# Emission timing of the residual-row prefetch in the output-projection phase of the streaming mixer kernel

A Trainium2 kernel in Tile, reviewed for correctness before it was run.

## The reference

~~~python
import jax, jax.numpy as jnp
from jax import lax
import numpy as np
D_MODEL = 1024
BATCH = 1
SEQ = 2048
DEPTH = 1
DEC_BATCH = 8
DEC_SEQ = 16
PAST_LEN = 1024
CHUNK = 64
D_MIX = D_MODEL
D_POOL = D_MIX // 4
D_GMLP = (D_MIX - D_POOL) // 2
D_CONV = D_MIX - D_POOL - D_GMLP
POOL_WINDOWS = (2, 4, 8, 16)
N_POOL_GROUPS = len(POOL_WINDOWS)
POOL_GROUP = D_POOL // N_POOL_GROUPS
POOL_CTX = max(POOL_WINDOWS) - 1
GMLP_CHUNK = 128
GMLP_HEADS = 4
GMLP_HEAD_DIM = D_GMLP // GMLP_HEADS
CONV_WIDTH = 31
CONV_CTX = CONV_WIDTH - 1
COL_SIZES = (D_POOL, D_POOL, D_GMLP, D_GMLP, D_GMLP, D_CONV, D_CONV, D_CONV)
D_IN = sum(COL_SIZES)
SPLITS = tuple(int(s) for s in np.cumsum(COL_SIZES)[:-1])
ALPHA = (2 * DEPTH) ** 0.25
BETA = (8 * DEPTH) ** -0.25
LN_EPS = 1e-5
kernel_name = 'hybrid_pool_gmlp_conformer_stream_step'
def layer_norm(x, g, b):
    xf = x.astype(jnp.float32)
    mu = jnp.mean(xf, axis=-1, keepdims=True)
    xc = xf - mu
    var = jnp.mean(xc * xc, axis=-1, keepdims=True)
    y = xc * lax.rsqrt(var + LN_EPS) * g.astype(jnp.float32) + b.astype(jnp.float32)
    return y.astype(x.dtype)
def pool_mixer(ext, a, pos0, pool_w, pool_scale):
    B, T, _ = a.shape
    cs = jnp.cumsum(ext.astype(jnp.float32), axis=1)
    cs = jnp.pad(cs, ((0, 0), (1, 0), (0, 0)))
    pos = pos0 + jnp.arange(T)
    af = a.astype(jnp.float32)
    diffs = []
    for g, w in enumerate(POOL_WINDOWS):
        sl = slice(g * POOL_GROUP, (g + 1) * POOL_GROUP)
        s = cs[:, POOL_CTX + 1:POOL_CTX + 1 + T, sl] - cs[:, POOL_CTX + 1 - w:POOL_CTX + 1 - w + T, sl]
        cnt = jnp.minimum(w, pos + 1).astype(jnp.float32)
        diffs.append(s / cnt[None, :, None] - af[..., sl])
    d = jnp.stack(diffs, axis=2)
    y = jnp.einsum('btgc,gce->btge', d, pool_w.astype(jnp.float32)).reshape(B, T, D_POOL)
    return (y * pool_scale.astype(jnp.float32)).astype(a.dtype)
def spatial_mix(v, w_s, b_s):
    B, T, _ = v.shape
    nc = -(-T // GMLP_CHUNK)
    pad = nc * GMLP_CHUNK - T
    vp = jnp.pad(v, ((0, 0), (0, pad), (0, 0))).reshape(B, nc, GMLP_CHUNK, GMLP_HEADS, GMLP_HEAD_DIM)
    mask = jnp.tril(jnp.ones((GMLP_CHUNK, GMLP_CHUNK), dtype=bool))
    wm = jnp.where(mask[None], w_s, jnp.zeros_like(w_s))
    z = jnp.einsum('hts,bnshc->bnthc', wm, vp) + jnp.transpose(b_s)[:, :, None]
    return z.reshape(B, nc * GMLP_CHUNK, D_GMLP)[:, :T]
def conformer_tail(ext, conv_w, conv_b, ln_g, ln_b, pw_w, pw_b):
    y = lax.conv_general_dilated(ext, conv_w[:, None, :].astype(ext.dtype), (1,), 'VALID',
                                 dimension_numbers=('NWC', 'WIO', 'NWC'),
                                 feature_group_count=D_CONV) + conv_b
    y = jax.nn.silu(layer_norm(y, ln_g, ln_b))
    return jnp.einsum('btc,ce->bte', y, pw_w) + pw_b
def mixer_layer(x, pool_left, conv_left, pos0, w_in, pool_w, pool_scale, gmlp_ln_g, gmlp_ln_b,
                gmlp_w, gmlp_b, conv_w, conv_b, conv_ln_g, conv_ln_b, conv_pw_w, conv_pw_b,
                w_out, b_out, ln_g, ln_b):
    h = jnp.einsum('btd,de->bte', x, w_in)
    a, g_a, u, v, g_b, c1, c2, g_c = jnp.split(h, SPLITS, axis=-1)
    pool_ext = jnp.concatenate([pool_left.astype(a.dtype), a], axis=1)
    y_a = pool_mixer(pool_ext, a, pos0, pool_w, pool_scale)
    v_n = layer_norm(v, gmlp_ln_g, gmlp_ln_b)
    y_b = u * spatial_mix(v_n, gmlp_w, gmlp_b)
    c = c1 * jax.nn.sigmoid(c2)
    conv_ext = jnp.concatenate([conv_left.astype(c.dtype), c], axis=1)
    y_c = conformer_tail(conv_ext, conv_w, conv_b, conv_ln_g, conv_ln_b, conv_pw_w, conv_pw_b)
    mixed = jnp.concatenate([jax.nn.silu(g_a) * y_a, jax.nn.silu(g_b) * y_b,
                             jax.nn.silu(g_c) * y_c], axis=-1)
    out = jnp.einsum('bte,ed->btd', mixed, w_out) + b_out
    x_new = layer_norm(ALPHA * x + out, ln_g, ln_b)
    return x_new, pool_ext[:, -POOL_CTX:], conv_ext[:, -CONV_CTX:], v_n
def setup_inputs(seed: int = 0) -> dict:
    key = jax.random.key(seed)
    ks = jax.random.split(key, 24)
    f32 = jnp.float32
    nrm = lambda k, s, sc: (jax.random.normal(k, s, f32) * sc)
    return {
        'x_prompt': nrm(ks[0], (BATCH, SEQ, D_MODEL), 1.0),
        'x_sample': nrm(ks[1], (DEC_BATCH, DEC_SEQ, D_MODEL), 1.0),
        'state_pool': nrm(ks[2], (DEPTH, DEC_BATCH, POOL_CTX, D_POOL), 1.0),
        'state_conv': nrm(ks[3], (DEPTH, DEC_BATCH, CONV_CTX, D_CONV), 0.5),
        'w_in': nrm(ks[4], (DEPTH, D_MODEL, D_IN), D_MODEL ** -0.5),
        'pool_w': nrm(ks[5], (DEPTH, N_POOL_GROUPS, POOL_GROUP, POOL_GROUP), POOL_GROUP ** -0.5),
        'pool_scale': 1.0 + nrm(ks[6], (DEPTH, D_POOL), 0.02),
        'gmlp_ln_g': 1.0 + nrm(ks[7], (DEPTH, D_GMLP), 0.02),
        'gmlp_ln_b': nrm(ks[8], (DEPTH, D_GMLP), 0.02),
        'gmlp_w': nrm(ks[9], (DEPTH, GMLP_HEADS, GMLP_CHUNK, GMLP_CHUNK), GMLP_CHUNK ** -0.5),
        'gmlp_b': 1.0 + nrm(ks[10], (DEPTH, GMLP_HEADS, GMLP_CHUNK), 0.02),
        'conv_w': nrm(ks[11], (DEPTH, CONV_WIDTH, D_CONV), CONV_WIDTH ** -0.5),
        'conv_b': nrm(ks[12], (DEPTH, D_CONV), 0.02),
        'conv_ln_g': 1.0 + nrm(ks[13], (DEPTH, D_CONV), 0.02),
        'conv_ln_b': nrm(ks[14], (DEPTH, D_CONV), 0.02),
        'conv_pw_w': nrm(ks[15], (DEPTH, D_CONV, D_CONV), D_CONV ** -0.5),
        'conv_pw_b': nrm(ks[16], (DEPTH, D_CONV), 0.02),
        'w_out': nrm(ks[17], (DEPTH, D_MIX, D_MODEL), BETA * D_MIX ** -0.5),
        'b_out': nrm(ks[18], (DEPTH, D_MODEL), 0.02),
        'ln_g': 1.0 + nrm(ks[19], (DEPTH, D_MODEL), 0.02),
        'ln_b': nrm(ks[20], (DEPTH, D_MODEL), 0.02),
    }
def reference(x_prompt, x_sample, state_pool, state_conv, w_in, pool_w, pool_scale, gmlp_ln_g,
              gmlp_ln_b, gmlp_w, gmlp_b, conv_w, conv_b, conv_ln_g, conv_ln_b, conv_pw_w,
              conv_pw_b, w_out, b_out, ln_g, ln_b):
    Bp = x_prompt.shape[0]
    hp, hs = x_prompt, x_sample
    pool_p, conv_p, pool_s, conv_s, v_s = [], [], [], [], []
    for l in range(DEPTH):
        params = (w_in[l], pool_w[l], pool_scale[l], gmlp_ln_g[l], gmlp_ln_b[l], gmlp_w[l], gmlp_b[l],
                  conv_w[l], conv_b[l], conv_ln_g[l], conv_ln_b[l], conv_pw_w[l], conv_pw_b[l],
                  w_out[l], b_out[l], ln_g[l], ln_b[l])
        zp = jnp.zeros((Bp, POOL_CTX, D_POOL), hp.dtype)
        zc = jnp.zeros((Bp, CONV_CTX, D_CONV), hp.dtype)
        hp, np_pool, np_conv, _ = mixer_layer(hp, zp, zc, 0, *params)
        pool_p.append(np_pool)
        conv_p.append(np_conv)
        hs, ns_pool, ns_conv, ns_v = mixer_layer(hs, state_pool[l], state_conv[l], PAST_LEN, *params)
        pool_s.append(ns_pool)
        conv_s.append(ns_conv)
        v_s.append(ns_v)
    new_pool_prompt = jnp.stack(pool_p)
    new_conv_prompt = jnp.stack(conv_p)
    new_pool_sample = jnp.stack(pool_s)
    new_conv_sample = jnp.stack(conv_s)
    new_gmlp_v_sample = jnp.stack(v_s)
    return (hp, hs, new_pool_prompt, new_conv_prompt, new_pool_sample, new_conv_sample, new_gmlp_v_sample)
_first_inputs = setup_inputs
def setup_inputs(seed=0):
    import zlib
    import numpy as np
    out = dict(_first_inputs(seed))
    spreads = {}
    factors = {'pool_scale': 8.0,
     'gmlp_ln_g': 2.816,
     'gmlp_ln_b': 2.975,
     'gmlp_b': 8.0,
     'conv_b': 8.0,
     'conv_ln_g': 8.0,
     'conv_ln_b': 8.0,
     'conv_pw_b': 8.0,
     'b_out': 3.542,
     'ln_g': 2.834,
     'ln_b': 2.949}
    for name, (base, spread) in spreads.items():
        noise = np.random.default_rng([zlib.crc32(name.encode()), seed]).standard_normal(out[name].shape)
        drawn = base * np.exp(spread * noise) if base else spread * noise
        out[name] = __import__('jax').numpy.asarray(drawn.astype(out[name].dtype))
    for name, factor in factors.items():
        out[name] = (out[name] * factor).astype(out[name].dtype)
    return out
_narrow_inputs = setup_inputs
def setup_inputs(seed=0):
    out = dict(_narrow_inputs(seed))
    wider = {'pool_scale': 6.86,
     'gmlp_ln_g': 3.17,
     'gmlp_ln_b': 3.17,
     'gmlp_b': 4.73,
     'conv_ln_g': 7.03,
     'conv_ln_b': 7.61,
     'conv_pw_b': 5.08,
     'ln_g': 3.18,
     'ln_b': 3.19}
    for name, times in wider.items():
        mean = out[name].mean()
        out[name] = (mean + times * (out[name] - mean)).astype(out[name].dtype)
    return out
_drawn_inputs = setup_inputs
def setup_inputs(seed=0):
    import zlib
    import numpy as np
    out = dict(_drawn_inputs(seed))
    spreads = {}
    factors = {}
    for name, (base, spread) in spreads.items():
        noise = np.random.default_rng([zlib.crc32(name.encode()), seed]).standard_normal(out[name].shape)
        drawn = base * np.exp(spread * noise) if base else spread * noise
        out[name] = __import__('jax').numpy.asarray(drawn.astype(out[name].dtype))
    for name, factor in factors.items():
        out[name] = (out[name] * factor).astype(out[name].dtype)
    return out
~~~

## The kernel before

This version deadlocked:

~~~text
DeadlockException: Deadlock detected!
Tile xr_6101 (needed by I-6102, InstDMACopy from kernel.py::676) is waiting for a slot of tag 'xr' (without tag= or offset=, a tile's tag is its name) of pool 'outp' (bufs=4); all of that tag's slots are held by xr_5812, xr_5814, xr_5816, xr_5818.
Tile tb_c_6369 (needed by I-6370, InstMatmult from kernel.py::384) is waiting for a slot of tag 'tr' of pool 'pst' (bufs=2); all of that tag's slots are held by tp_c_6222, tp_c_6269.
If the tiles on a line above must be live at the same time, raise bufs= for their tag or give some of them another tag.
  line 797, in kernel: with tile.TileContext(nc) as tc:
~~~

~~~python
import heapq
from contextlib import ExitStack
import concourse.bass as bass
import concourse.tile as tile
from concourse import mybir
from concourse._compat import with_exitstack
from concourse.masks import make_identity
F32 = mybir.dt.float32
F32R = mybir.dt.float32r
AF = mybir.ActivationFunctionType
ALU = mybir.AluOpType
D = 1024
P = 128
KT = D // P
SEQ = 2048
NB, TS = 8, 16
NTILE = SEQ // P + 1
POOLC, CONVC = 15, 30
TAPS = 31
ALPHA = 2.0 ** 0.25
EPS = 1e-5
COL = {"a": 0, "ga": 256, "u": 512, "v": 896, "gb": 1280, "c1": 1664, "c2": 2048, "gc": 2432}
GROUPS = [
    [("c2", 0), ("c1", 0), ("c2", 1)],
    [("c1", 1), ("c2", 2), ("c1", 2)],
    [("ga", 0), ("a", 0)],
    [("ga", 1), ("a", 1)],
    [("v", 0), ("v", 1), ("v", 2)],
    [("gb", 0), ("gb", 1), ("gb", 2)],
    [("u", 0), ("u", 1), ("u", 2)],
    [("gc", 0), ("gc", 1), ("gc", 2)],
]
BLOCKS = [list(range(0, 6)), list(range(6, 12)), list(range(12, 17))]
TMAX = 768
TAILQ = 9
RING, STAGE = 6, 4
START = 6.0
WARM = 10
STEP = 3.9
CST = {}
_n = 0
for _name, _w in [("cb", 3), ("clg", 3), ("clb", 3), ("pwb", 3), ("psc", 2), ("bs", 4), ("bss", 4),
                  ("invw", 2), ("mask", 2), ("cnt", 32), ("cw", 3 * TAPS)]:
    CST[_name] = (_n, _n + _w)
    _n += _w
NCST = _n
def splits(total):
    tiles = total // P
    n = -(-tiles // 3)
    out, t = [], 0
    for i in range(n):
        w = -(-(tiles - t) // (n - i))
        out.append((t * P, w * P))
        t += w
    return out
@with_exitstack
def encoder_kernel(ctx: ExitStack, tc: tile.TileContext, a):
    nc = tc.nc
    PS = bass.MemoryType.PSUM
    const = ctx.enter_context(tc.tile_pool(name="const", bufs=1))
    core = ctx.enter_context(tc.tile_pool(name="core", bufs=1))
    psm = ctx.enter_context(tc.tile_pool(name="psm", bufs=6, space=PS))
    pst = ctx.enter_context(tc.tile_pool(name="pst", bufs=2, space=PS))
    dram = ctx.enter_context(tc.tile_pool(name="dram", bufs=1, space=bass.MemoryType.DRAM))
    ctx.enter_context(tc.manual_schedule())
    class Clock:
        pe = START
        dve = 0.0
        seq = 0
    events, fill = [], []
    def after(us, fn):
        Clock.seq += 1
        heapq.heappush(events, (Clock.pe + us, Clock.seq, fn))
    def run_fill():
        while fill and Clock.dve < Clock.pe:
            fill.pop(0)[1]()
    def drain(tag=None):
        while fill and (tag is None or any(t == tag for t, _ in fill)):
            fill.pop(0)[1]()
    def poll(us):
        Clock.pe += us
        while events and events[0][0] <= Clock.pe:
            heapq.heappop(events)[2]()
        run_fill()
    def flush():
        while events:
            heapq.heappop(events)[2]()
    class Vector:
        def __getattr__(self, name):
            fn = getattr(nc.vector, name)
            def call(*args, **kw):
                size = kw["in_"] if name.startswith("bn") else kw["out"] if "out" in kw else args[0]
                n = 1
                for d in size.shape[1:]:
                    n *= d
                over = 0.13 if name == "scalar_tensor_tensor" else 0.07
                Clock.dve += over + n / (1920 if name == "tensor_scalar" else 960)
                return fn(*args, **kw)
            return call
    vec = Vector()
    warm = const.tile([P, 1], F32, name="warm")
    nc.vector.memset(warm, 0.0)
    nc.scalar.activation(out=warm, in_=warm, func=AF.Silu)
    mhalf = const.tile([P, 1], F32, name="mhalf")
    nc.gpsimd.memset(mhalf, -0.5)
    ring = {}
    def split(hi, lo, src, then=None):
        nc.scalar.copy(hi, src)
        def low():
            vec.tensor_tensor(out=lo, in0=src, in1=hi.bitcast(F32), op=ALU.subtract)
            if then is not None:
                then()
        if ring.get("ready"):
            after(1.0, low)
        else:
            low()
    def stage():
        return core.tile([P, TMAX], F32, tag="stage", bufs=STAGE, name="stage")
    class Piece:
        def __init__(self, key, src, cols):
            self.key, self.n, self.cols = key, src.shape[1], cols
            self.st = stage()[:, :self.n * cols].rearrange("p (k c) -> p k c", k=self.n)
            nc.sync.dma_start(out=self.st, in_=src)
        def split(self, then=None):
            hi = core.tile([P, 2, 384], F32R, tag="whi", bufs=RING, name="whi")
            lo = core.tile([P, 2, 384], F32R, tag="wlo", bufs=RING, name="wlo")
            split(hi[:, :self.n, :self.cols], lo[:, :self.n, :self.cols], self.st, then)
            ring.setdefault(self.key, []).append((hi, lo))
    def wslice(key, k, c0, n):
        hi, lo = ring[key][k // 2]
        return hi[:, k % 2, c0:c0 + n], lo[:, k % 2, c0:c0 + n]
    def mm3(outs, kdim=KT, hook=None):
        for k in range(kdim):
            for ps, lhs, rhs in outs:
                lh, ll = lhs(k)
                rh, rl = rhs(k)
                nc.tensor.matmul(ps, lh, rh, start=(k == 0), stop=False)
                nc.tensor.matmul(ps, lh, rl, start=False, stop=False)
                nc.tensor.matmul(ps, ll, rh, start=False, stop=(k == kdim - 1))
            if hook is not None:
                hook(k)
            poll(sum(3 * (o[0].shape[-1] / 2400 + 0.0025) for o in outs))
        Clock.dve = max(Clock.dve, Clock.pe)
    gofs = []
    o = 0
    for g in GROUPS:
        gofs.append(o)
        o += len(g) * P * KT
    def w_in(key, g):
        w = len(GROUPS[g]) * P
        v = a["w_in"][:, gofs[g]:gofs[g] + KT * w].rearrange("p (k c) -> p k c", k=KT)
        return [lambda k0=k0: Piece(key, v[:, k0:k0 + 2, :], w) for k0 in range(0, KT, 2)]
    xhi = [None] * (KT // 2)
    xlo = [None] * (KT // 2)
    class XRow:
        def __init__(self, b, k):
            self.k, self.T = k, len(BLOCKS[b]) * P
            t0 = BLOCKS[b][0] * P
            self.st = stage()[:, :self.T]
            nc.sync.dma_start(out=self.st, in_=a["xT"][k * P:(k + 1) * P, t0:t0 + self.T])
        def split(self, then=None):
            kp, h = divmod(self.k, 2)
            if h == 0:
                xhi[kp] = core.tile([P, 2, TMAX], F32R, tag=f"xhi{kp}", name=f"xhi{kp}")
                xlo[kp] = core.tile([P, 2, TMAX], F32R, tag=f"xlo{kp}", name=f"xlo{kp}")
            split(xhi[kp][:, h, :self.T], xlo[kp][:, h, :self.T], self.st, then)
    def xslice(k, t0, n):
        return xhi[k // 2][:, k % 2, t0:t0 + n], xlo[k // 2][:, k % 2, t0:t0 + n]
    wz = const.tile([P, 512], mybir.dt.bfloat16, name="wz")
    nc.gpsimd.memset(wz, 0.0)
    wps = pst.tile([P, 512], F32, tag="tr", name="wps")
    for _ in range(WARM):
        nc.tensor.matmul(wps, wz[:, 0:P], wz, start=True, stop=True)
    wg = w_in((0, 0), 0)
    wv = a["w_in"][:, 0:KT * 384].rearrange("p (k c) -> p k c", k=KT)
    w0 = stage().rearrange("p (k c) -> p k c", k=2)
    whi0 = core.tile([P, 2, 384], F32R, tag="whi", bufs=RING, name="whi")
    wlo0 = core.tile([P, 2, 384], F32R, tag="wlo", bufs=RING, name="wlo")
    ring[0, 0] = [(whi0, wlo0)]
    rows = []
    for k in range(2):
        nc.sync.dma_start(out=w0[:, k, :], in_=wv[:, k, :])
        rows.append(XRow(0, k))
    w1 = wg[1]()
    for k in range(2):
        nc.vector.tensor_copy(whi0[:, k, :], w0[:, k, :])
        nc.vector.tensor_tensor(out=wlo0[:, k, :], in0=w0[:, k, :], in1=whi0[:, k, :].bitcast(F32),
                                op=ALU.subtract)
        rows[k].split()
    w1.split()
    for k in range(2, KT, 2):
        rows = [XRow(0, k), XRow(0, k + 1)]
        if k < 6:
            w1 = wg[k // 2 + 1]()
        for r in rows:
            r.split()
        if k < 6:
            w1.split()
    cst = const.tile([P, NCST], F32, name="cst")
    nc.sync.dma_start(out=cst, in_=a["cst"])
    def C(name, j=0, n=1):
        return cst[:, CST[name][0] + j:CST[name][0] + j + n]
    ident = const.tile([P, P], F32, name="ident")
    make_identity(nc, ident)
    cw = const.tile([P, 3 * TAPS], F32, name="cw")
    nc.vector.tensor_scalar_mul(cw, C("cw", 0, 3 * TAPS), 0.5)
    cp = ctx.enter_context(tc.tile_pool(name="convp", bufs=1))
    tmp_cm = tc.tile_pool(name="tmp", bufs=1, reuse_waits="tile")
    tmp = tmp_cm.__enter__()
    vg = tmp.tile([P, 384], F32, name="vg")
    vb = tmp.tile([P, 384], F32, name="vb")
    wst = tmp.tile([P, 4, P], F32, name="wst_c")
    wss = tmp.tile([P, 4, P], F32, name="wss_c")
    pw = tmp.tile([P, 2, P], F32, name="poolw")
    nc.gpsimd.memset(wss, 0.0)
    nc.gpsimd.memset(pw, 0.0)
    def load_v():
        nc.sync.dma_start(out=vg, in_=a["gmlp_ln_g"].partition_broadcast(P))
        nc.sync.dma_start(out=vb, in_=a["gmlp_ln_b"].partition_broadcast(P))
        nc.sync.dma_start(out=wst, in_=a["gw"])
    def load_pool():
        for j in range(2):
            for h in range(2):
                r = slice(h * 64, h * 64 + 64)
                nc.sync.dma_start(out=pw[r, j, r], in_=a["pool_w"][2 * j + h])
    def load_small():
        for i in range(NB):
            r = slice(i * TS, (i + 1) * TS)
            nc.sync.dma_start(out=wss[r, :, r], in_=a["gw"][0:TS, :, 0:TS])
    def keep_lower(w):
        nc.gpsimd.affine_select(out=w, in_=w, compare_op=ALU.is_ge, fill=0.0, base=0,
                                pattern=[[0, 4], [1, P]], channel_multiplier=-1)
    after(12, load_pool)
    after(32, load_v)
    after(45, lambda: keep_lower(wst))
    after(130, load_small)
    after(145, lambda: keep_lower(wss))
    mixd = [dram.tile([P, D], F32, name=f"mix{i}") for i in range(NTILE)]
    halo_a = const.tile([P, 2, POOLC], F32, name="halo_a")
    halo_c = const.tile([P, 3, CONVC], F32, name="halo_c")
    nc.gpsimd.memset(halo_a, 0.0)
    nc.gpsimd.memset(halo_c, 0.0)
    exts = cp.tile([P, 3, NB, CONVC + TS], F32, name="cexts")
    aexts = tmp.tile([P, 2, NB, POOLC + TS], F32, name="aexts")
    def load_states():
        for j in range(3):
            nc.sync.dma_start(out=exts[:, j, :, 0:CONVC], in_=a["state_conv"][j * P:(j + 1) * P])
        for j in range(2):
            nc.sync.dma_start(out=aexts[:, j, :, 0:POOLC], in_=a["state_pool"][j * P:(j + 1) * P])
    def double_states():
        nc.gpsimd.tensor_scalar(exts[:, :, :, 0:CONVC], exts[:, :, :, 0:CONVC], 2.0, 0.0,
                                op0=ALU.mult, op1=ALU.add)
    after(240, load_states)
    after(255, double_states)
    def stats(src, npiece, nm, then):
        st = const.tile([P, npiece, 6], F32, tag=f"st{npiece}", bufs=4, name=nm + "st")
        for i in range(npiece):
            vec.bn_stats(out=st[:, i, :], in_=src(i))
        mv = const.tile([P, 2], F32, tag="mv", bufs=4, name=nm + "mv")
        vec.bn_aggr(out=mv, in_=st.rearrange("p a b -> p (a b)"))
        def rest():
            r = rstd(mv, nm)
            after(1.2, lambda: then(*r))
        after(1.0, rest)
    def rstd(mv, nm):
        rs = const.tile([P, 1], F32, tag="rs", bufs=4, name=nm + "rs")
        nc.gpsimd.tensor_scalar(rs, mv[:, 1:2], 1.0, EPS, op0=ALU.mult, op1=ALU.add)
        nc.gpsimd.tensor_tensor(out=rs, in0=rs, in1=mhalf, op=ALU.pow)
        nm_ = const.tile([P, 1], F32, tag="nm", bufs=4, name=nm + "nm")
        nc.gpsimd.tensor_scalar(nm_, mv[:, 0:1], rs, -1.0, op0=ALU.mult, op1=ALU.mult)
        return rs, nm_
    def normalise(out, src, rs, nm_):
        nc.scalar.activation(out=out, in_=src, func=AF.Identity, scale=rs, bias=nm_)
    pwhi = const.tile([P, 3, 384], F32R, name="pwhi")
    pwlo = const.tile([P, 3, 384], F32R, name="pwlo")
    def load_pw():
        st = [stage()[:, :384] for _ in range(3)]
        for k in range(3):
            nc.sync.dma_start(out=st[k], in_=a["conv_pw_w"][k * P:(k + 1) * P, :])
        for k in range(3):
            split(pwhi[:, k, :], pwlo[:, k, :], st[k])
    conv_state = {}
    def prompt_width(b):
        return min(len(BLOCKS[b]), SEQ // P - BLOCKS[b][0]) * P
    def c_in(b, todo, wkey, hook=None):
        T, Tp = len(BLOCKS[b]) * P, prompt_width(b)
        runs, pss = [], {}
        for what, j, c0 in todo:
            if what == "c2":
                drain(j)
                ext = cp.tile([P, CONVC + TMAX], F32, tag=f"cext{j}", name=f"cext{j}")
                conv_state[(b, "ext", j)] = ext
                nc.gpsimd.tensor_copy(ext[:, 0:CONVC], halo_c[:, j, :])
            for t0, n in splits(T):
                ps = psm.tile([P, 512], F32, tag="mm", name="ps_c")
                pss[(what, j, t0)] = ps
                runs.append((ps[:, :n], lambda k, c0=c0: wslice(wkey, k, c0, P),
                             lambda k, t0=t0, n=n: xslice(k, t0, n)))
        if len(todo) > 1:
            mm3(runs)
        for what, j, c0 in todo:
            ext = conv_state[(b, "ext", j)]
            for t0, n in splits(T):
                if len(todo) == 1:
                    mm3([runs.pop(0)], hook=hook if t0 > 0 else None)
                ps = pss[(what, j, t0)]
                m = max(min(n, Tp - t0), 0)
                pieces = []
                if m > 0:
                    pieces.append((ext[:, CONVC + t0:CONVC + t0 + m], ps[:, :m]))
                if m < n:
                    pieces.append((exts[:, j, :, CONVC:], ps[:, m:n].rearrange("p (b t) -> p b t", b=NB)))
                for e, p in pieces:
                    if what == "c2":
                        nc.scalar.activation(out=e, in_=p, func=AF.Tanh, scale=0.5)
                    else:
                        vec.scalar_tensor_tensor(out=e, in0=e, scalar=1.0, in1=p,
                                                       op0=ALU.add, op1=ALU.mult)
            if what == "c1":
                nc.gpsimd.tensor_copy(halo_c[:, j, :], ext[:, Tp:Tp + CONVC])
                if conv_state.get("held") is None:
                    conv(b, j)
                else:
                    conv_state["held"].append(lambda j=j: conv(b, j))
    def conv(b, j):
        T, Tp = len(BLOCKS[b]) * P, prompt_width(b)
        ext = conv_state[(b, "ext", j)]
        acc = cp.tile([P, TMAX], F32, tag=f"acc{j}", name=f"acc{j}")
        conv_state[(b, "acc", j)] = acc
        parts = [(acc[:, 0:Tp], lambda k: ext[:, k:k + Tp])]
        if T > Tp:
            parts.append((acc[:, Tp:T].rearrange("p (b t) -> p b t", b=NB),
                          lambda k: exts[:, j, :, k:k + TS]))
        def tap(k, out, src):
            w = cw[:, j * TAPS + k:j * TAPS + k + 1]
            if k == 0:
                vec.tensor_scalar(out, src(k), w, C("cb", j), op0=ALU.mult, op1=ALU.add)
            else:
                vec.scalar_tensor_tensor(out=out, in0=src(k), scalar=w, in1=out, op0=ALU.mult, op1=ALU.add)
        for k in range(TAPS):
            for out, src in parts:
                fill.append((j, lambda k=k, out=out, src=src: tap(k, out, src)))
        if T > Tp:
            def states():
                ns = cp.tile([P, 384], F32, tag="s", name="ncs")[:, :(1 + NB) * CONVC]
                ns = ns.rearrange("p (i t) -> p i t", t=CONVC)
                nc.scalar.mul(ns[:, 0, :], ext[:, Tp:Tp + CONVC], 0.5)
                nc.scalar.mul(ns[:, 1:, :], exts[:, j, :, TS:TS + CONVC], 0.5)
                nc.sync.dma_start(out=a["o_conv_p"][j * P:(j + 1) * P], in_=ns[:, 0, :])
                nc.sync.dma_start(out=a["o_conv_s"][j * P:(j + 1) * P], in_=ns[:, 1:, :])
            after(4, states)
    def c_gate(b, todo, wkey, hook=None):
        T = len(BLOCKS[b]) * P
        runs = []
        for j, c0 in todo:
            if j == 0:
                conv_state[(b, "sg")] = cp.tile([P, 3, TMAX], F32, tag="sgc", name="sgc")
            for t0, n in splits(T):
                ps = psm.tile([P, 512], F32, tag="mm", name="ps_gc")
                runs.append((ps[:, :n], lambda k, c0=c0: wslice(wkey, k, c0, P),
                             lambda k, t0=t0, n=n: xslice(k, t0, n)))
        if len(todo) > 1:
            mm3(runs, hook=hook)
        sg = conv_state[(b, "sg")]
        for j, c0 in todo:
            for t0, n in splits(T):
                r = runs.pop(0)
                if len(todo) == 1:
                    mm3([r], hook=hook if t0 > 0 else None)
                nc.scalar.activation(out=sg[:, j, t0:t0 + n], in_=r[0], func=AF.Silu)
    def tail_steps(b):
        st = {}
        def there(t0, i):
            tp = pst.tile([P, 384], F32, tag="tr", name="tp_c")
            for j in range(3):
                nc.tensor.transpose(tp[:, j * P:(j + 1) * P],
                                    conv_state[(b, "acc", j)][:, t0 + i * P:t0 + (i + 1) * P], ident)
            z = cp.tile([P, 384], F32, tag="zc", bufs=6, name="zc")
            after(0.4, lambda: stats(lambda _: tp, 1, "c", lambda rs, nm_: normalise(z, tp, rs, nm_)))
            st["z", t0, i] = z
        def back(t0, n, j):
            tb = pst.tile([P, 384], F32, tag="tr", name="tb_c")
            for i in range(n // P):
                nc.tensor.transpose(tb[:, i * P:(i + 1) * P], st["z", t0, i][:, j * P:(j + 1) * P], ident)
            s = cp.tile([P, 384], F32, tag="s", name="s")
            hi = cp.tile([P, 384], F32R, tag=f"shi{j}", name="shi")
            lo = cp.tile([P, 384], F32R, tag=f"slo{j}", name="slo")
            def gate():
                nc.scalar.activation(out=s[:, :n], in_=tb[:, :n], func=AF.Silu,
                                     scale=C("clg", j), bias=C("clb", j))
                split(hi[:, :n], lo[:, :n], s[:, :n])
            after(0.4, gate)
            st["s", t0, j] = (hi, lo)
        def pointwise(t0, n, j):
            nt = n // P
            if j == 0:
                st["m", t0] = cp.tile([P, 3, 3, P], F32, tag="mixs", bufs=1, name="mixs")
            m = st["m", t0]
            sg = conv_state[(b, "sg")]
            ps = psm.tile([P, 512], F32, tag="mm", name="ps_pw")
            mm3([(ps[:, :n], lambda k: (pwhi[:, k, j * P:(j + 1) * P], pwlo[:, k, j * P:(j + 1) * P]),
                  lambda k: (st["s", t0, k][0][:, :n], st["s", t0, k][1][:, :n]))], 3)
            vec.scalar_tensor_tensor(
                out=m[:, :nt, j, :], scalar=C("pwb", j), op0=ALU.add, op1=ALU.mult,
                in0=ps[:, :n].rearrange("p (i t) -> p i t", t=P),
                in1=sg[:, j, t0:t0 + n].rearrange("p (i t) -> p i t", t=P))
            if j == 2:
                for i in range(nt):
                    after(2, lambda i=i: nc.sync.dma_start(out=mixd[BLOCKS[b][t0 // P + i]][:, 5 * P:8 * P],
                                                           in_=m[:, i].rearrange("p j t -> p (j t)")))
        todo = splits(len(BLOCKS[b]) * P)
        for t0, n in todo:
            for i in range(n // P):
                yield lambda: there(t0, i)
        held, conv_state["held"] = conv_state["held"], None
        for fn in held:
            fn()
        for t0, n in todo:
            yield None
            for j in range(3):
                yield lambda: back(t0, n, j)
            yield None
            for j in range(3):
                yield lambda: pointwise(t0, n, j)
    def spread(steps):
        def go():
            try:
                fn = next(steps)
            except StopIteration:
                return
            if fn is not None:
                fn()
            after(STEP, go)
        go()
    b_state = {}
    def b_v(b, wkey, hook=None):
        tiles = BLOCKS[b]
        zb = tmp.tile([P, TMAX // P, 384], F32, tag="wide", name="zb")
        b_state[b] = zb
        i = 0
        while i < len(tiles):
            run = [q for q in tiles[i:i + 3] if q < NTILE - 1] or [tiles[i]]
            sample = run[0] == NTILE - 1
            vn = tmp.tile([P, 3, 384], F32, tag="vn", bufs=2, name="vn")
            for r, q in enumerate(run):
                ps = psm.tile([P, 512], F32, tag="mm", name="ps_v")
                t0 = (i + r) * P
                mm3([(ps[:, :384], lambda k: xslice(k, t0, P), lambda k: wslice(wkey, k, 0, 384))],
                    hook=hook if i + r == len(tiles) - 1 else None)
                def norm(rs, nm_, o=vn[:, r, :], ps=ps):
                    normalise(o, ps[:, :384], rs, nm_)
                    def gain():
                        nc.gpsimd.tensor_tensor(out=o, in0=o, in1=vg, op=ALU.mult)
                        nc.gpsimd.tensor_tensor(out=o, in0=o, in1=vb, op=ALU.add)
                    after(0.8, gain)
                stats(lambda _: ps[:, :384], 1, "v", norm)
            if sample:
                after(7, lambda vn=vn: nc.sync.dma_start(out=a["o_v"], in_=vn[:, 0, :]))
            def mix(hs, i=i, n=len(run), vn=vn, sample=sample):
                for h in hs:
                    ps = psm.tile([P, 512], F32, tag="mm", name="ps_z")
                    pv = ps[:, :n * 96].rearrange("p (r c) -> p r c", c=96)
                    nc.tensor.matmul(pv, (wss if sample else wst)[:, h, :], vn[:, :n, h * 96:(h + 1) * 96],
                                     start=True, stop=True)
                    nc.scalar.activation(out=zb[:, i:i + n, h * 96:(h + 1) * 96], in_=pv, func=AF.Identity,
                                         bias=C("bss" if sample else "bs", h), scale=1.0)
            after(10, lambda mix=mix: mix((0, 1)))
            after(11.5, lambda mix=mix: mix((2, 3)))
            i += len(run)
    def b_gate(b, wkey, hook=None):
        zb = b_state[b]
        for i in range(len(BLOCKS[b])):
            ps = psm.tile([P, 512], F32, tag="mm", name="ps_gb")
            mm3([(ps[:, :384], lambda k: xslice(k, i * P, P), lambda k: wslice(wkey, k, 0, 384))],
                hook=hook if i == len(BLOCKS[b]) - 1 else None)
            sg = tmp.tile([P, 384], F32, tag="sg", bufs=4, name="sgb")
            nc.scalar.activation(out=sg, in_=ps[:, :384], func=AF.Silu)
            after(11, lambda i=i, sg=sg: nc.gpsimd.tensor_tensor(out=zb[:, i, :], in0=zb[:, i, :], in1=sg,
                                                                op=ALU.mult))
    def b_u(b, wkey, hook=None):
        zb = b_state[b]
        for i, q in enumerate(BLOCKS[b]):
            ps = psm.tile([P, 512], F32, tag="mm", name="ps_u")
            mm3([(ps[:, :384], lambda k: xslice(k, i * P, P), lambda k: wslice(wkey, k, 0, 384))],
                hook=hook if i == len(BLOCKS[b]) - 1 else None)
            def out(ps=ps, i=i, q=q):
                yb = tmp.tile([P, 384], F32, tag="yb", bufs=2, name="yb")
                vec.tensor_tensor(out=yb, in0=ps[:, :384], in1=zb[:, i, :], op=ALU.mult)
                def turn():
                    tp = pst.tile([P, 384], F32, tag="tr", name="tp_b")
                    for j in range(3):
                        nc.tensor.transpose(tp[:, j * P:(j + 1) * P], yb[:, j * P:(j + 1) * P], ident)
                    st = tmp.tile([P, 384], F32, tag="yt", bufs=2, name="yt")
                    after(0.4, lambda: nc.scalar.copy(st, tp))
                    after(2.4, lambda: nc.sync.dma_start(out=mixd[q][:, 2 * P:5 * P], in_=st))
                after(3, turn)
            if i < 3:
                after(4, out)
            else:
                out()
    a_state = {}
    def a_gate(b, j, wkey, c0, hook=None):
        T = len(BLOCKS[b]) * P
        sg = tmp.tile([P, TMAX], F32, tag="sga", bufs=2, name="sga")
        a_state[j] = sg
        for t0, n in splits(T):
            ps = psm.tile([P, 512], F32, tag="mm", name="ps_ga")
            mm3([(ps[:, :n], lambda k: wslice(wkey, k, c0, P), lambda k: xslice(k, t0, n))],
                hook=hook if t0 > 0 else None)
            nc.scalar.activation(out=sg[:, t0:t0 + n], in_=ps[:, :n], func=AF.Silu)
    def a_main(b, j, wkey, c0, hook=None):
        T, Tp = len(BLOCKS[b]) * P, prompt_width(b)
        ext = tmp.tile([P, 1152], F32, tag="vn", bufs=2, name="aext")[:, :POOLC + TMAX]
        nc.gpsimd.tensor_copy(ext[:, 0:POOLC], halo_a[:, j, :])
        for t0, n in splits(T):
            ps = psm.tile([P, 512], F32, tag="mm", name="ps_a")
            mm3([(ps[:, :n], lambda k: wslice(wkey, k, c0, P), lambda k: xslice(k, t0, n))],
                hook=hook if t0 > 0 else None)
            m = max(min(n, Tp - t0), 0)
            if m > 0:
                nc.scalar.copy(ext[:, POOLC + t0:POOLC + t0 + m], ps[:, :m])
            if m < n:
                nc.scalar.copy(aexts[:, j, :, POOLC:], ps[:, m:n].rearrange("p (b t) -> p b t", b=NB))
        nc.gpsimd.tensor_copy(halo_a[:, j, :], ext[:, Tp:Tp + POOLC])
        d = tmp.tile([P, 1152], F32, tag="vn", bufs=2, name="dpool")
        def windows(x, s1, s2, out, L, first):
            cur, w, bufs_ = x, 1, [s1, s2]
            for step in range(1 if j == 0 else 3):
                lo = 2 * w - 1
                dst = bufs_[step % 2]
                vec.tensor_tensor(out=dst(lo, L), in0=cur(lo, L), in1=cur(lo - w, L - w), op=ALU.add)
                cur, w = dst, 2 * w
            dst = s2 if cur is s1 else s1
            vec.scalar_tensor_tensor(out=dst(POOLC, L), in0=cur(POOLC - w, L - w), scalar=C("mask", j),
                                           in1=cur(POOLC, L), op0=ALU.mult, op1=ALU.add)
            if first:
                vec.tensor_tensor(out=dst(POOLC, POOLC + 16), in0=dst(POOLC, POOLC + 16),
                                        in1=C("cnt", 16 * j, 16), op=ALU.mult)
            vec.scalar_tensor_tensor(out=out, in0=dst(POOLC, L), scalar=C("invw", j), in1=x(POOLC, L),
                                           op0=ALU.mult, op1=ALU.subtract)
        wide = tmp.tile([P, TMAX // P, 384], F32, tag="wide", name="s12").rearrange("p a b -> p (a b)")
        s1, s2 = wide[:, 0:POOLC + TMAX], wide[:, POOLC + TMAX:2 * (POOLC + TMAX)]
        windows(lambda p, q: ext[:, p:q], lambda p, q: s1[:, p:q], lambda p, q: s2[:, p:q],
                d[:, 0:Tp], POOLC + Tp, b == 0)
        if T > Tp:
            r1 = tmp.tile([P, NB, POOLC + TS], F32, tag="r1", name="r1")
            r2 = tmp.tile([P, NB, POOLC + TS], F32, tag="r2", name="r2")
            windows(lambda p, q: aexts[:, j, :, p:q], lambda p, q: r1[:, :, p:q], lambda p, q: r2[:, :, p:q],
                    d[:, Tp:T].rearrange("p (b t) -> p b t", b=NB), POOLC + TS, False)
            def states():
                nc.sync.dma_start(out=a["o_pool_p"][j * P:(j + 1) * P], in_=ext[:, Tp:Tp + POOLC])
                nc.sync.dma_start(out=a["o_pool_s"][j * P:(j + 1) * P], in_=aexts[:, j, :, TS:TS + POOLC])
            after(4, states)
        sg = a_state[j]
        def mix(t0, n):
            ps = psm.tile([P, 512], F32, tag="mm", name="ps_pool")
            nc.tensor.matmul(ps[:, :n], pw[:, j, :], d[:, t0:t0 + n], start=True, stop=True)
            st = tmp.tile([P, 384], F32, tag="ya", bufs=2, name="ya")
            vec.scalar_tensor_tensor(out=st[:, :n], in0=ps[:, :n], scalar=C("psc", j),
                                           in1=sg[:, t0:t0 + n], op0=ALU.mult, op1=ALU.mult)
            for i in range(n // P):
                after(2, lambda i=i: nc.sync.dma_start(out=mixd[BLOCKS[b][t0 // P + i]][:, j * P:(j + 1) * P],
                                                       in_=st[:, i * P:(i + 1) * P]))
        for i, (t0, n) in enumerate(splits(T)):
            after(9 + 2 * i, lambda t0=t0, n=n: mix(t0, n))
    class Loader:
        def __init__(self, jobs):
            self.jobs, self.out, self.used = list(jobs), [], 0
            self.start()
        def start(self):
            while self.jobs and self.used + self.jobs[0][1] <= STAGE:
                fn, w = self.jobs.pop(0)
                self.used += w
                self.out.append((fn(), w))
        def next(self, n=1):
            for _ in range(n):
                if self.out:
                    job, w = self.out.pop(0)
                    job.split(lambda w=w: self.free(w))
        def free(self, w):
            self.used -= w
            self.start()
        def hook(self, plan):
            return lambda k: self.next(plan.get(k, 0))
    LASTB, LASTG = len(BLOCKS) - 1, len(GROUPS) - 1
    def group_work(b, g, hook):
        key, group = (b, g), GROUPS[g]
        what = group[0][0]
        if what in ("v", "gb", "u"):
            {"v": b_v, "gb": b_gate, "u": b_u}[what](b, key, hook)
        elif what in ("c1", "c2"):
            todo = [(w, j, c * P) for c, (w, j) in enumerate(group)]
            if g == 0:
                c_in(b, todo[:2], key)
                todo = todo[2:]
            for i, t in enumerate(todo):
                c_in(b, [t], key, hook if i == len(todo) - 1 else None)
        elif g == LASTG:
            c_gate(b, [(0, 0)], key)
            c_gate(b, [(1, P), (2, 2 * P)], key, hook)
        else:
            for c, (what, j) in enumerate(group):
                {"ga": a_gate, "a": a_main}[what](b, j, key, c * P, hook if c == len(group) - 1 else None)
    ring["ready"] = True
    after(60, load_pw)
    for b in range(len(BLOCKS)):
        if b > 0:
            drain()
            conv_state["held"] = []
            spread(tail_steps(b - 1))
        for g in range(LASTG):
            loads = Loader([(fn, 1) for fn in w_in((b, g + 1), g + 1)])
            after(6, loads.next)
            after(9, loads.next)
            group_work(b, g, loads.hook({1: 1, 3: 1}))
        if b < LASTB:
            W = [(fn, 1) for fn in w_in((b + 1, 0), 0)]
            X = [(lambda k=k: XRow(b + 1, k), 1) for k in range(KT)]
            loads = Loader(W[:2] + X[:1] + W[2:3] + X[1:3] + W[3:] + X[3:])
            group_work(b, LASTG, loads.hook({1: 1, 2: 1, 3: 2, 4: 2, 5: 2, 6: 2, 7: 1}))
            loads.next(2)
            X = None
    flush()
    tmp_cm.__exit__(None, None, None)
    op = ctx.enter_context(tc.tile_pool(name="outp", bufs=1, reuse_waits="tile"))
    ahead = {}
    class Mixed:
        def __init__(self, q):
            self.q = q
            self.st = [(c0, n, stage()[:, :n]) for c0, n in ((0, TMAX), (TMAX, D - TMAX))]
            for c0, n, st in self.st:
                nc.sync.dma_start(out=st, in_=mixd[q][:, c0:c0 + n])
        def split(self, then=None):
            mhi = op.tile([P, KT, P], F32R, tag="mhi", bufs=3, name="mhi")
            mlo = op.tile([P, KT, P], F32R, tag="mlo", bufs=3, name="mlo")
            for c0, n, st in self.st:
                split(mhi.rearrange("p k t -> p (k t)")[:, c0:c0 + n],
                      mlo.rearrange("p k t -> p (k t)")[:, c0:c0 + n], st, then if c0 > 0 else None)
            ahead[self.q] = (mhi, mlo)
    wv = a["w_out"].rearrange("(k p) c -> p k c", p=P)
    wo = []
    class WRow:
        def __init__(self, k):
            self.k, self.st = k, stage()
            nc.sync.dma_start(out=self.st, in_=wv[:, k, 0:TMAX])
        def split(self, then=None):
            kp, h = divmod(self.k, 2)
            if h == 0:
                wo.append((core.tile([P, 2, TMAX], F32R, tag=f"xhi{kp}", name=f"wohi{kp}"),
                           core.tile([P, 2, TMAX], F32R, tag=f"xlo{kp}", name=f"wolo{kp}")))
            split(wo[kp][0][:, h, :], wo[kp][1][:, h, :], self.st, then)
    jobs = [(lambda q=q: Mixed(q), 2) for q in range(3)]
    for kp in range(KT // 2):
        jobs += [(lambda k=k: WRow(k), 1) for k in (2 * kp, 2 * kp + 1)]
        jobs.append((lambda kp=kp: Piece("wo", wv[:, 2 * kp:2 * kp + 2, TMAX:D], D - TMAX), 1))
    loads = Loader(jobs)
    group_work(LASTB, LASTG, loads.hook({1: 2, 2: 1, 3: 2, 4: 1, 5: 2, 6: 1}))
    while loads.out:
        loads.next()
        flush()
    bc = {}
    for nm in ("b_out", "ln_g", "ln_b"):
        bc[nm] = op.tile([P, D], F32, name=nm)
        nc.sync.dma_start(out=bc[nm], in_=a[nm].partition_broadcast(P))
    nc.gpsimd.tensor_scalar(bc["b_out"], bc["b_out"], 1.0 / ALPHA, 0.0, op0=ALU.mult, op1=ALU.add)
    def wout(k, c0, n):
        if c0 >= TMAX:
            return wslice("wo", k, c0 - TMAX, n)
        hi, lo = wo[k // 2]
        return hi[:, k % 2, c0:c0 + n], lo[:, k % 2, c0:c0 + n]
    NS = ((0, 384), (384, 384), (768, 256))
    resid = {}
    last = const.tile([P, KT, 6], F32, name="last")
    def load_resid(q):
        xr = op.tile([P, D], F32, tag="xr", bufs=4, name="xr")
        nc.sync.dma_start(out=xr, in_=a["x_prompt"][q * P:(q + 1) * P, :] if q < NTILE - 1 else a["x_sample"])
        resid[q] = xr
    def add_bias(q):
        nc.gpsimd.tensor_tensor(out=resid[q], in0=resid[q], in1=bc["b_out"], op=ALU.add)
    def out_runs(q):
        mhi, mlo = ahead.pop(q)
        runs = []
        for c0, n in NS:
            ps = psm.tile([P, 512], F32, tag="mm", name="ps_o")
            runs.append((ps[:, :n], lambda k: (mhi[:, k, :], mlo[:, k, :]), lambda k, c0=c0, n=n: wout(k, c0, n)))
        return runs
    def out_finish(q, runs, together):
        y = resid[q]
        for (c0, n), r in zip(NS, runs):
            if not together:
                mm3([r])
            vec.scalar_tensor_tensor(out=y[:, c0:c0 + n], in0=y[:, c0:c0 + n], scalar=ALPHA,
                                     in1=r[0], op0=ALU.mult, op1=ALU.add)
            if q == NTILE - 1:
                for i in range(c0 // P, (c0 + n) // P):
                    vec.bn_stats(out=last[:, i, :], in_=y[:, i * P:(i + 1) * P])
        dst = a["o_y"][q * P:(q + 1) * P, :] if q < NTILE - 1 else a["o_ys"]
        if q < NTILE - 1:
            def norm(rs, nm_):
                normalise(y, y, rs, nm_)
                after(1.2, gain)
            def gain():
                vec.tensor_tensor(out=y, in0=y, in1=bc["ln_g"], op=ALU.mult)
                vec.tensor_tensor(out=y, in0=y, in1=bc["ln_b"], op=ALU.add)
                after(2.5, lambda: nc.sync.dma_start(out=dst, in_=y))
            after(0.2, lambda: stats(lambda i: y[:, i * 512:(i + 1) * 512], 2, "o", norm))
        else:
            mv = const.tile([P, 2], F32, name="lmv")
            vec.bn_aggr(out=mv, in_=last.rearrange("p a b -> p (a b)"))
            rs, nm_ = rstd(mv, "l")
            c2 = slice(768, D)
            normalise(y[:, c2], y[:, c2], rs, nm_)
            nc.gpsimd.tensor_tensor(out=y[:, c2], in0=y[:, c2], in1=bc["ln_g"][:, c2], op=ALU.mult)
            nc.gpsimd.tensor_tensor(out=y[:, c2], in0=y[:, c2], in1=bc["ln_b"][:, c2], op=ALU.add)
            for c in (slice(0, 384), slice(384, 768)):
                vec.scalar_tensor_tensor(out=y[:, c], in0=y[:, c], scalar=mv[:, 0:1], in1=bc["ln_g"][:, c],
                                         op0=ALU.subtract, op1=ALU.mult)
                vec.scalar_tensor_tensor(out=y[:, c], in0=y[:, c], scalar=rs, in1=bc["ln_b"][:, c],
                                         op0=ALU.mult, op1=ALU.add)
                nc.sync.dma_start(out=dst[:, c], in_=y[:, c])
            nc.sync.dma_start(out=dst[:, c2], in_=y[:, c2])
    for q in range(4):
        load_resid(q)
    for q in range(3):
        add_bias(q)
    both = [out_runs(q) for q in range(2)]
    mm3([r for t in both for r in t])
    for q in range(2):
        out_finish(q, both[q], True)
    tail = tail_steps(LASTB)
    nxt = Mixed(3)
    for q in range(2, NTILE):
        if tail is not None and (not fill or q == TAILQ):
            drain()
            conv_state["held"] = []
            after(2.5, lambda tail=tail: spread(tail))
            tail = None
        if q + 1 < NTILE:
            after(3, nxt.split)
            nxt = Mixed(q + 2) if q + 2 < NTILE else None
            after(3, lambda q=q: add_bias(q + 1))
        if 4 <= q + 2 < NTILE:
            after(7 if q == 2 else 1, lambda q=q: load_resid(q + 2))
        out_finish(q, out_runs(q), False)
    flush()
_OUTS = {
    "o_y": (SEQ, D), "o_ys": (P, D), "o_pool_p": (256, POOLC), "o_conv_p": (384, CONVC),
    "o_pool_s": (256, NB, POOLC), "o_conv_s": (384, NB, CONVC), "o_v": (P, 384),
}
def kernel(**inputs):
    import numpy as np
    import concourse.bacc as bacc
    from concourse.bass_utils import run_bass_kernel_spmd
    x = {k: np.asarray(v) for k, v in inputs.items()}
    f32 = np.float32
    xs = x["x_sample"].reshape(P, D)
    win = x["w_in"][0]
    parts = []
    for g in GROUPS:
        cols = np.concatenate([win[:, COL[n] + j * P:COL[n] + (j + 1) * P] for n, j in g], axis=1)
        parts.append(cols.reshape(KT, P, -1).transpose(1, 0, 2).reshape(P, -1))
    cst = np.zeros((P, NCST), f32)
    def put(name, arr):
        cst[:, CST[name][0]:CST[name][1]] = arr
    for name, key, n in (("cb", "conv_b", 3), ("clg", "conv_ln_g", 3), ("clb", "conv_ln_b", 3),
                         ("pwb", "conv_pw_b", 3), ("psc", "pool_scale", 2)):
        put(name, x[key][0].reshape(n, P).T)
    put("bs", x["gmlp_b"][0].T)
    put("bss", np.concatenate([x["gmlp_b"][0][:, :TS].T] * NB, axis=0))
    put("cw", x["conv_w"][0].T.reshape(3, P, TAPS).transpose(1, 0, 2).reshape(P, 3 * TAPS))
    win_of = [[2, 4], [8, 16]]
    for j in range(2):
        for h in range(2):
            r, w = slice(64 * h, 64 * h + 64), win_of[j][h]
            cst[r, CST["invw"][0] + j] = 1.0 / w
            cst[r, CST["mask"][0] + j] = float(h)
            for t in range(16):
                cst[r, CST["cnt"][0] + 16 * j + t] = w / min(w, t + 1)
    arrays = {
        "xT": np.concatenate([x["x_prompt"][0].T, xs.T], axis=1),
        "x_prompt": x["x_prompt"][0], "x_sample": xs,
        "w_in": np.concatenate(parts, axis=1), "w_out": x["w_out"][0],
        "cst": cst, "gw": x["gmlp_w"][0].transpose(2, 0, 1), "pool_w": x["pool_w"][0],
        "conv_pw_w": x["conv_pw_w"][0],
        "state_pool": x["state_pool"][0].transpose(2, 0, 1),
        "state_conv": x["state_conv"][0].transpose(2, 0, 1),
        "gmlp_ln_g": x["gmlp_ln_g"][0], "gmlp_ln_b": x["gmlp_ln_b"][0],
        "b_out": x["b_out"][0], "ln_g": x["ln_g"][0], "ln_b": x["ln_b"][0],
    }
    arrays = {f"in_{k}": np.ascontiguousarray(v) for k, v in arrays.items()}
    nc = bacc.Bacc("TRN2", target_bir_lowering=False, num_devices=1, dynamic_dma_scratch_size=1024)
    aps = {}
    for k, v in arrays.items():
        aps[k[3:]] = nc.dram_tensor(k, v.shape, mybir.dt.from_np(v.dtype), kind="ExternalInput").ap()
    for k, s in _OUTS.items():
        aps[k] = nc.dram_tensor(k, s, F32, kind="ExternalOutput").ap()
    with tile.TileContext(nc) as tc:
        encoder_kernel(tc, aps)
    got = run_bass_kernel_spmd(nc, [arrays], core_ids=[0]).results[0]
    return (
        got["o_y"].reshape(1, SEQ, D),
        got["o_ys"].reshape(NB, TS, D),
        np.ascontiguousarray(got["o_pool_p"].T).reshape(1, 1, POOLC, 256),
        np.ascontiguousarray(got["o_conv_p"].T).reshape(1, 1, CONVC, 384),
        np.ascontiguousarray(got["o_pool_s"].transpose(1, 2, 0))[None],
        np.ascontiguousarray(got["o_conv_s"].transpose(1, 2, 0))[None],
        got["o_v"].reshape(1, NB, TS, 384),
    )
~~~

## The change

The kernel emits instructions under a manual schedule driven by a model clock, so the position of many of the DMAs on the sync queue, the in-loop residual loads among them, is set by `after(...)` delays. The previous build deadlocked in the output phase: a residual load waited for an `xr` slot while the store that frees that slot sat behind it. This version delays the first in-loop residual load so that it is emitted after the stores of the first two output tiles. The arithmetic, tiles and pools are unchanged.

~~~diff
--- before.py
+++ after.py
@@ -739,9 +739,9 @@
             after(3, nxt.split)
             nxt = Mixed(q + 2) if q + 2 < NTILE else None
             after(3, lambda q=q: add_bias(q + 1))
         if 4 <= q + 2 < NTILE:
-            after(7 if q == 2 else 1, lambda q=q: load_resid(q + 2))
+            after(9.5 if q == 2 else 1, lambda q=q: load_resid(q + 2))
         out_finish(q, out_runs(q), False)
     flush()
 _OUTS = {
     "o_y": (SEQ, D), "o_ys": (P, D), "o_pool_p": (256, POOLC), "o_conv_p": (384, CONVC),
~~~

## The check

The check is the build for the chip, then a run in the instruction-level simulator with its race detector on. The run must end, and the outputs must be finite and agree with the reference within bounds. The ways it can end:

A. it passes
B. a data race: two accesses to the same memory (SBUF, PSUM or DRAM) that nothing orders, a PSUM bank conflict among them
C. a semaphore race: a wait that different increments can meet, or an increment or clear that is not ordered with a wait and can change what the wait sees
D. deadlock or hang: instructions wait on each other for ever, whether the build finds the cycle, the simulator stops, or the run times out
E. NaN or inf turns up in an output or on the way
F. wrong values: finite, but they differ from the reference by more than the check allows
G. a read of memory that was never written or still holds another tile's data, or an access out of bounds
H. the build refuses the kernel: no space, an operand or instruction that the hardware rules do not allow, or a check of the builder such as low-precision accumulation
I. the chip stops the program with an error

## The review, before the run

The diff moves one event, `load_resid(4)` in trip q=2. First question: was that event the whole deadlock, and does 9.5 clear it?

**xr slots (bufs=4) and sync-queue order, highest risk.** Tiles q=0..3 hold all four slots. `load_resid(4)` needs tile 0 released, and the last accessor of tile 0 is its store on the same in-order sync queue. Let T0 be the clock after the joint `mm3`. Trip q=2 polls every 3·(384/2400+0.0025)=0.4875 µs for 16 steps (to 7.8), then every 0.3275 µs for 8 steps (to 10.42).

The store chain is 0.2, 1.0, 1.2, 1.2, 2.5, each rounded up to a poll:
- stats at 0.4875
- `rest` at 1.95
- `norm` at 3.4125
- `gain` at 4.875
- store due 7.375, emitted at 7.8

Old load: due 7.0, emitted at 7.3125, ahead of the store, which is the reported cycle. New load: due 9.5, emitted at 9.765, behind both stores, since tile 1's chain fires at the same polls.

**Later xr loads.** `load_resid(5)` is emitted near 11.88; store 1 is out at 7.8. From then on the chain takes at most 6.1 + 5·0.4875 ≈ 8.5 µs. The load needing that slot comes a full trip plus 1 µs later (≥11.4). For example, store 2 is at 18.22 and `load_resid(6)` at 22.3. `add_bias(4)` fires near 13.8, after `resid[4]` exists.

**Second line of the report: `tr`, held by two `tp_c`.** The tile ids fit a tail that starts in q=2, so the held pair are the fourth and fifth `there`. `add_bias(4)` on GpSimd (13.8) waited for the stuck load, and the `rstd` of those two tiles follows it on GpSimd. Their `normalise` therefore never ran and `tb_c` starved. The third `there` has its `rstd` before 13.8, which matches exactly two tiles being held. It is a consequence, not a second cycle. With the load moved, the fifth `normalise` is emitted near 22.3 and the first `tb_c` near 26.7.

**Other slots past the old stopping point.**
- `stage` (4): `Mixed(q+2)` reuses buffers whose split was emitted in the previous trip at about +3.4, low half about 1.5 later. Safe.
- `mhi`/`mlo` (3): the split for q+1 reuses q-2, whose matmuls are already emitted. Safe.
- `mm` (6): each `ps_o` is evacuated right after its run; a nested `ps_pw` adds one. Safe.
- `mixs` (1): the second group starts about five steps after the first group's stores. Safe.
- `shi`/`slo` (1): the second `back` follows the last first-group `pointwise`. Safe.
- `mv`, `rs`, `nm` (4): at most three chains are open. Safe.
- `zc` (6): five new tiles, with the previous block's already consumed. Safe.

**mixd written before it is read.** Tracing `Mixed(12)` before the tail's store would read unwritten DRAM. The tail's first there step is near 2.9 and steps are about 4 µs apart. Tiles 12–14 are stored near 57, while `Mixed(12)` is issued at 83 or later. Tiles 15–16 are stored near 92, while `Mixed(15)` is issued past 114. Safe. A start only at `TAILQ` would not leave this room, but the ids rule that out.

**PSUM.** Interleaved groups use separate banks, so one group's start flag does not disturb another. `bn_stats` and `normalise` on one `tp` are ordered through `mv` and `rs`. Safe.

**Space.** About 13 + 96 + 56 + 52 KiB for const, core, convp and outp comes to roughly 217 KiB. That is under the 224 KiB partition the Trainium skill's SBUF page gives, with the DMA scratch cut to 1024 bytes. The diff leaves it unchanged.

**Numerics.** The doubled conv path (`tanh`+1, taps ×0.5, states ×2), bias/ALPHA in the residual, window counts, causal masks and the three-product hi/lo matmul agree with the reference. The diff touches none of them.

**Least trust:** the hand-timed emission order in the output loop. For the first load, the margin between 7.8 and 9.765 is about two microseconds of model clock, but trace order is deterministic.

Chances: A 86%, B 2%, C 1%, D 5%, E 1%, F 2%, G 1%, H 1%, I 1%.

Forecast: A

## The result

The version passed the check.

## Why

**Residual slots.** Code order in the earlier version:
- `for q in range(4): load_resid(q)` writes the four holders. Their numbers, 5812 to 5818, rise by two: one tile and one DMA per call.
- The next `xr` tile is the one from `load_resid(4)`, which is the waiter `xr_6101`.
- The store of tile 0, `nc.sync.dma_start(out=dst, in_=y)`, comes after that.

The load and the store share the sync engine. The Trainium skill's page "Trainium Architecture — The Big Picture" gives each engine one instruction stream. So the load waited for a slot held by tile 0, and tile 0 needed a store queued behind the load.

The model clock shows the reversal. Count from the end of the joint `mm3`. Trip q=2 polls every 0.4875 µs for 16 steps, to 7.8, and then every 0.3275 µs, to 10.42. The delays 0.2, 1.0, 1.2, 1.2 and 2.5 fire at 0.4875, 1.95, 3.4125, 4.875 and 7.8. The store is due at 7.375.
- With `after(7 if q == 2 else 1, ...)` the load fires at 7.3125, one poll before the store.
- With `after(9.5 if q == 2 else 1, ...)` it fires at 9.765, after the stores of tiles 0 and 1.

The two builds differ only in this number, and the later one passes.

**The second line of the tool text.** `tb_c` waited for a `tr` slot held by two `tp_c`. The `there` steps come before the `back` steps in code order, so the holders precede the waiter. `add_bias(4)` on GpSimd, near 13.8, needs the stuck load. An `rstd` emitted later on GpSimd stays behind it, so `normalise` cannot release `tp`. The change touches neither `pst` nor the tail, yet this wait is gone too. That decides that it was a consequence.

**Later loads.** `load_resid(5)` fires near 11.88, after the store of tile 1 at 7.8. `load_resid(6)` fires near 22.3, after the store of tile 2 near 18.22. From then on a load trails the matching tile's finish by a full trip plus 1 µs, and the store chain takes at most about 8.5 µs.

**`mixd`.** From tile 12 on, `Mixed(q + 2)` reads columns that this tail must already have stored. The tail starts early because the test `not fill or q == TAILQ` is met long before trip 9. The earlier report supports this: `tb_c_6369` is only 268 numbers after `xr_6101`, about two trips' worth, since each trip holds 72 matmuls besides its other work. With a start in trip 2, tiles 12 to 14 are stored near 57 and read at 83 or later.

**Slips that would break it (not run).**
- A delay below 7.375 still puts the load ahead of the store, since events at one poll fire by due time.
- A delay beyond about 13.42 lets `add_bias(4)` run before `resid[4]` exists, which is a key error while the code is being built.
- A tail that started only at trip 9 would make `Mixed(12)` read rows not yet stored.

**Not settled.** No emission times are printed; those above come from the code. The pass does not show that 9.5 is better than, say, 8. It also does not test the slot claims for `stage`, `mhi`, `zc` and the rest beyond this one emission order.

## On a chip

The code fixes the order of instructions when it is built, so the model clock cannot reorder them on a chip; what stays open is whether its hand-set times match the chip; a mismatch would cost stalls and speed. Nothing shown measures the F32R three-product matmuls or the run time on a chip.

## The review in hindsight

The review was right. The deciding step was to replay the poll clock with rounding: "Old load: due 7.0, emitted at 7.3125, ahead of the store" against "New load: due 9.5, emitted at 9.765, behind both stores". That reproduced the reported cycle first and then showed it removed.

The second decisive step was reading the `tr` line as "a consequence, not a second cycle", by following `add_bias(4)` on GpSimd into the `rstd` of the held tiles. Taking the two report lines as independent faults would have pointed to D.

It also went past the old stopping point, to the later `xr` loads and the `mixd` reads, where a second fault could have been hidden. It gave a margin for the lower side of the window. For the upper side it noted that `add_bias(4)` fires near 13.8, after `resid[4]` exists, without naming the limit this sets on the delay, near 13.42; 9.5 lies well inside it.

## What to carry to other kernels

When a delay or position moves in a hand-scheduled kernel, recompute where the load and the store that frees its slot land on their shared queue, with the rounding to the points where events fire. Check both limits: after the release it needs, and before its first reader. When a deadlock report lists several waits, follow each holder back through the in-order engines, because one stuck load can hold up an unrelated pool. Then trace on past the old stopping point for reads that now come earlier than their writes.
